# A change to a kernel

A Trainium2 kernel in raw Bass. Each change is traced through the code before it is run; then its result is given, and at the end why.

## The inputs

From the reference program:

~~~python
D_MODEL = 2048
BATCH = 1
SEQ = 256
DEPTH = 1
GRID_W = 64
CTX_LEN = 256
N_MIXERS = 3
N_MOD = 6
EPS = 1e-6
NEG_INF = -1e30
D_FF = 5632
FFN_CONV = 3
CHUNK = 128
A_WIDTH = 2 * D_MODEL
A_GROUPS = 16
NA_HEADS = 16
NA_HEAD_DIM = D_MODEL // NA_HEADS
NA_KH_MAX = 8
NA_KW = 16
RNN_WIDTH = D_MODEL
RNN_HEADS = 16
RNN_HEAD_DIM = RNN_WIDTH // RNN_HEADS
RNN_CONV = 4
RG_C = 8.0
N_A_LAYERS = (DEPTH + N_MIXERS - 1) // N_MIXERS
N_B_LAYERS = (DEPTH + N_MIXERS - 2) // N_MIXERS
N_C_LAYERS = (DEPTH + N_MIXERS - 3) // N_MIXERS
DEPTH_2 = 2
CHUNK_2 = 64
N_META = 16
ROPE_THETA = 500000.0
NORM_EPS = 1e-5
N_A_LAYERS_2 = DEPTH_2 // 2
N_B_LAYERS_2 = DEPTH_2 - N_A_LAYERS_2
A_HEADS = 8
A_HEAD_DIM = D_MODEL // (2 * A_HEADS)
A_ROT = A_HEAD_DIM // 4
A_QBLOCK = 128
B_HEAD_DIM = 64
B_Q_HEADS = D_MODEL // B_HEAD_DIM
B_KV_HEADS = 4
B_GROUP = B_Q_HEADS // B_KV_HEADS
B_ROT = B_HEAD_DIM // 4
WINDOW = 128
WINDOW_CHUNKS = WINDOW // CHUNK_2
_drawn_inputs = setup_inputs
def setup_inputs(seed=0):
    out = dict(first_inputs(seed))
    for name, value in second_inputs(seed + 1).items():
        if name != "x":
            out[name + "_2"] = value
    return out
def setup_inputs(seed=0):
    import zlib
    import numpy as np
    out = dict(_drawn_inputs(seed))
    spreads = {}
    factors = {'ffn_conv_b': 3.44,
     'a_norm_2': 3.418,
     'a_lambda_q2_2': 3.05,
     'a_subln_2': 6.989,
     'kv_norm_2': 8.0,
     'b_norm_2': 8.0,
     'b_sinks_2': 8.0,
     'final_norm_2': 2.751}
    for name, (base, spread) in spreads.items():
        noise = np.random.default_rng([zlib.crc32(name.encode()), seed]).standard_normal(out[name].shape)
        drawn = base * np.exp(spread * noise) if base else spread * noise
        out[name] = jnp.asarray(drawn.astype(out[name].dtype))
    for name, factor in factors.items():
        out[name] = (out[name] * factor).astype(out[name].dtype)
    return out
~~~

## The kernel

This version passes the check below. Parts that the changes do not touch are left out, as marked.

~~~python
from contextlib import ExitStack
import concourse.bass as bass
from concourse import mybir
F32 = mybir.dt.float32
F32R = mybir.dt.float32r
ALU = mybir.AluOpType
ACT = mybir.ActivationFunctionType
AX = mybir.AxisListType
P = 128
D = 2048
T = 256
NM = 16
L = T + NM
KT = D // P
# ... lines 15 to 22 left out
BLK = ((0, 128), (128, 16), (144, 128))
# ... lines 24 to 34 left out
G_GATE = G_A + 12
G_AOUT = G_GATE + 4
G_KV = G_AOUT + 4
G_B = G_KV + 1
# ... lines 39 to 57 left out
KB = 1024
BASE = 16512
O_RAW, O_HI, O_LO = BASE, BASE + 32 * KB, BASE + 48 * KB
O_XT = BASE + 64 * KB
O_V = BASE + 98 * KB
O_W = BASE + 130 * KB
O_ACC = BASE + 164 * KB
O_H = BASE + 180 * KB
O_ADA = BASE + 196 * KB
O_S = BASE + 204 * KB
def at(G, t):
    return G + t // 8, t % 8
# ... lines 70 to 77 left out
F_PART_AT = {10: (0, 0, 64), 16: (1, 1, 64), 17: (0, 2, 80), 22: (2, 3, 64), 23: (1, 4, 80), 28: (3, 5, 64),
# ... lines 79 to 81 left out
B_SCALE = (52, 53, 54)
Y_TURN_AT = (11, 19, 27, 33)
B_TURN_AT = (13, 21, 29, 35)
B_IN_AT = {}
# ... lines 86 to 91 stand in the diff
    return x[:, c0:c0 + 2 * (P + NM)].rearrange("p (b q) -> p b q", q=P + NM)[:, :, 0:P]
def tiles_at(t, first):
    return range(6) if t == first else range(2 * t - 4, 2 * t - 2) if 4 < t < 10 else ()
class Own:
    def __init__(self, eng, sem, base=0):
        self.eng, self.sem, self.base, self.n = eng, sem, base, 0
# ... lines 98 to 101 left out
def units_before(G):
    return 8 * G - 64
def program(nc, a, out):
    with ExitStack() as ctx:
        sems = {}
        def sem(name):
            if name not in sems:
                sems[name] = ctx.enter_context(nc.semaphore(name))
            return sems[name]
        def place(name, shape, off, dt=F32):
            return nc.alloc_sbuf_tensor_at(name, shape, dt, offset=off)
        raw = place("raw", [P, 4, 2, 2, 512], O_RAW)
        rawv = place("rawv", [P, 4, D], O_RAW)
        whi = place("whi", [P, 4, 2, 512], O_HI, F32R)
        wlo = place("wlo", [P, 4, 2, 512], O_LO, F32R)
        xth = place("xth", [P, KT, T], O_XT, F32R)
        xtl = place("xtl", [P, KT, T], O_XT + 17408, F32R)
        xmh_ = place("xmh_", [P, KT * L + NM], O_XT, F32R)
        xml_ = place("xml_", [P, KT * L + NM], O_XT + 17408, F32R)
        xmh, xml = (x[:, 0:KT * L].rearrange("p (k q) -> p k q", q=L) for x in (xmh_, xml_))
        v = place("v", [P, 8, 2, 512], O_V)
        ush = place("ush", [P, 32, T], O_V, F32R)
        usl = place("usl", [P, 32, T], O_W, F32R)
# ... lines 125 to 143 left out
        dg = place("dg", [P, 3, P], O_V + 21 * KB)
# ... lines 145 to 177 left out
        tabB = place("tabB", [P, 2, L], O_V + 8704)
# ... lines 179 to 185 left out
        rb_b = place("rb_b", [P, 2, P], O_ACC + 12 * KB)
# ... lines 187 to 195 left out
        ident = place("ident", [P, P], O_S)
        ones = place("ones", [P, P], O_S + 512)
        cols = place("cols", [P, 114], O_S + 1024)
# ... lines 199 to 214 left out
        ps = ctx.enter_context(nc.psum_tensor("ps", [P, 8, 512], F32))
        C_C, C_G0, C_G1, C_AN, C_KVN, C_BN = (slice(16 * i, 16 * i + 16) for i in range(6))
        C_BS, C_SUB = 96, 112
        ld = [sem(f"slab{i}_loaded") for i in range(4)]
        ada_used = sem("ada01_used")
        hi_ready, lo_ready, unit_used = sem("hi_ready"), sem("lo_ready"), sem("unit_used")
# ... lines 221 to 231 left out
        def _(sp):
            def slab(G, q, w, k, col):
                if isinstance(G, int) and G == G_IN:
                    sp.wait_ge(ada_used, 4 * (G - 1) + q + 1)
                else:
                    sp.wait_ge(lo_ready, units_before(G) - 8 + 2 * q + 2)
                dst = raw[:, q].rearrange("p u k n -> p (u k) n")
                sp.dma_start(dst, tiles(w)[k][:, :, bass.ds(col, 512)]).then_inc(ld[q], 16)
# ... lines 240 to 243 left out
            for j in range(2):
                for i0, loop in (((0, False), (1, True)) if j == 0 else ((0, True),)):
                    def four(i):
                        for q in range(4):
# ... lines 248 to 250 left out
                            sp.dma_start(rawv[:, q], src).then_inc(ld[q], 16)
# ... lines 252 to 294 left out
        def _(pool):
            pool.memset(ident[:, :], 0.0).then_inc(sem("pool_own"), 1)
            pool.memset(ones[:, :], 1.0).then_inc(sem("const_ready"), 1)
# ... lines 298 to 321 left out
            def rsqrt(name, cin, cout, w, scale, eps, parts=P):
                x, y = st[0:parts, cin:cin + w], st[0:parts, cout:cout + w]
                pool.tensor_scalar(x, x, scale, eps, ALU.mult, ALU.add).then_inc(sem("rs1"), 1)
# ... lines 325 to 342 left out
            pool.wait_ge(sem("dg"), DG_AT["n2"])
# ... lines 344 to 374 left out
        def _(act):
            def load(dst, src, name):
                act.dma_start(dst, src).then_inc(sem(name), 16)
            def cast(G, r, first=False):
                if r % 2 == 0:
                    act.wait_ge(ld[r // 2], G * 16 + 16)
# ... lines 381 to 394 stand in the diff
                    if b:
                        act.wait_ge(sem("ss_" + name), b)
                    act.activation(junk[0:w, :], src, ACT.Square,
                                   accum_out=st[0:w, cin + b:cin + b + 1]).then_inc(sem("ss_" + name), 1)
            def part(name, n, srcs, i, col=64):
                nb = len(srcs)
                for b, src in enumerate(srcs):
# ... lines 402 to 407 left out
                    act.activation(junk_out, src[:, bass.ds(n * 512, 512)].rearrange("p (o n) -> p o n", o=1),
                                   ACT.Square, accum_out=st[0:w, bass.ds(n * nb + (col + b), 1)])\
                       .then_inc(sem("part"), 1)
            def spread(name, t, dests, first=4):
                for k in tiles_at(t, first):
                    act.wait_ge(sem("nt"), TILES0[name] + k + 1)
                    for e, (n, xh, gain, shift) in enumerate(dests):
# ... lines 415 to 418 left out
                        if shift is None:
                            hi = act.activation(dst, src, ACT.Copy, scale=gain[:, k:k + 1])
                        else:
                            if k > 1:
                                act.wait_ge(sem("nl"), TILES0[name] + k - 1)
                            act.activation(ntmp[:, k % 2, 0:n], src, ACT.Identity, bias=shift[:, k:k + 1],
                                           scale=gain[:, k:k + 1])
                            hi = act.activation(dst, src, ACT.Identity, bias=shift[:, k:k + 1], scale=gain[:, k:k + 1])
                        hi.then_inc(sem("nh"), 1)
# ... lines 428 to 439 left out
            def v_out(c, par):
                act.wait_ge(unit_used, c * 8 + 8)
# ... lines 442 to 467 left out
            def u_out(c, par):
                act.wait_ge(unit_used, c * 8 + 72)
# ... lines 470 to 478 left out
            def u_chunk(c, par, first=False, last=False):
                for r in range(8):
# ... lines 481 to 492 left out
                    if r == 6:
                        act.wait_ge(sem("ws_turned"), c + 1)
                        act.wait_ge(sem("rs"), RS_AT["v"])
                        for tok in range(2):
                            act.activation(wsc[:, tok].rearrange("p g q -> p (g q)"), ps[:, 6, 0:256], ACT.Copy,
                                           scale=st[:, 12 + tok:13 + tok]).then_inc(sem("wsc_ready"), 1)
# ... lines 499 to 537 left out
            def taps(y, bank, blk, fsem):
                for n in range(4):
                    act.activation(y[:, n], ps[:, bank + n, 0:T], ACT.Identity, bias=cw[:, 3, bass.ds(blk + n, 1)],
                                   scale=cw[:, 1, bass.ds(blk + n, 1)]).then_inc(sem(fsem), 1)
            def value_out(F):
                act.wait_ge(unit_used, units_of(F) + 16)
                taps(yv, 4, F * 4 + 44, "yv_ready")
            def h_out(F, f):
                act.wait_ge(sem("hs_done"), F + 1)
                act.activation(hth[:, bass.ds(f * 4, 4), :], hs[:, :, :], ACT.Copy).then_inc(sem("hth_ready"), 1)
            def a_in(t):
                if t in F_PART_AT:
                    n, i, col = F_PART_AT[t]
# ... lines 551 to 555 left out
                if t - 4 in A_TURN_AT:
                    k = A_TURN_AT.index(t - 4)
                    act.wait_ge(sem("nt"), TILES0["a"] + k + 1)
                    act.activation(token_cols(xmh_, k * L), token_cols(ps[:, 4 + k % 3, :], 0), ACT.Copy, scale=again[:, k:k + 1])\
                       .then_inc(sem("nh"), 1)
                if t == 14:
                    act.wait_ge(sem("meta_gained"), 1)
                    act.activation(xmh[:, :, P:P + NM], mt[:, :, :], ACT.Copy).then_inc(sem("meta_high"), 1)
            for p, ((f0, nf), (gu, gd)) in enumerate(zip(FPARTS, G_FFN)):
                ubase = units_before(gu) - 16 * f0
                units_of = lambda F, ub=ubase: F * 16 + ub
                def pair(f, first=False):
                    F = f + f0
                    for t in range(16):
# ... lines 570 to 573 left out
                        if t == 11:
                            act.wait_ge(unit_used, units_of(F) + 8)
# ... lines 576 to 611 left out
            def banks_out(n, G, func, dst, done):
                for c in range(4):
                    if c < 3:
                        act.wait_ge(bank_done, n * 3 + (c + 1))
                    else:
                        act.wait_ge(unit_used, units_before(G))
# ... lines 618 to 636 left out
            def group_act(j, t, before=True):
                if t == 1:
# ... lines 639 to 641 left out
                    act.activation(qt[:, :, :], qs[:, :, :], ACT.Copy).then_inc(sem("qk_moved"), 1)
                    act.activation(kt_[:, :, :], ks[:, :, :], ACT.Copy).then_inc(sem("qk_moved"), 1)
# ... lines 644 to 652 left out
            def heads(j, items=True, before=True):
                for t in range(24):
# ... lines 655 to 668 left out
                    cast(*at(G_A + j * 3, t))
# ... lines 670 to 674 left out
            def gate_out(g):
                for c in range(4):
                    act.wait_ge(sem("bank_read"), (12 + g) * 4 + (c + 1))
                    act.activation(gth[:, c, :], g2[:, c, :], ACT.Tanh, scale=0.5).then_inc(sem("gth_ready"), 1)
            def oth_out(g):
                act.wait_ge(sem("g_prod"), g + 1)
                act.activation(oth[:, 4 * g:4 * g + 4, :], g2[:, :, :], ACT.Copy).then_inc(sem("oth_ready"), 1)
            for t in range(40):
# ... lines 683 to 691 left out
                cast(*at(G_GATE, t))
            def y_out(j):
                banks_out(16 + j, G_AOUT + (j + 1), ACT.Copy, yt, "bank_read")
            for t in range(8, 40):
                if t % 8 == 3:
                    y_out(t // 8 - 1)
                if t in B_PART_AT:
                    j = B_PART_AT.index(t)
                    act.wait_ge(sem("y_added"), 3 * j + 3)
# ... lines 701 to 714 stand in the diff
                    act.wait_ge(sem("b_max"), n + 1)
                    act.activation(st[:, 136:140], st[:, 132:136], ACT.Exp).then_inc(sem("b_sexp"), 1)
                    for i in range(4):
                        act.activation(eb_[:, i, 0:nk], sb_[:, i, 0:nk], ACT.Exp, bias=st[:, 128 + i:129 + i],
                                       accum_out=st[:, 140 + i:141 + i]).then_inc(sem("b_exp"), 1)
                for n in quads(t, 6):
                    act.wait_ge(sem("b_wturned"), n + 1)
                    for kb in range(2 + n // 2 % 2):
                        w = BLK[kb][1]
                        cp = act.activation(wtb[0:w, kb], ps[0:w, TURN_BANK[kb], :].rearrange("p (i q) -> p i q", q=P),
                                            ACT.Copy)
                    cp.then_inc(sem("b_wt"), 1)
                for n in quads(t, 7):
# ... lines 728 to 730 left out
                    act.activation(rr[:, :, :], ps[:, 2, 256:512].rearrange("p (k q) -> p k q", q=P),
                                   ACT.Copy).then_inc(sem("rr_ready"), 1)
            def pair_out(n, func, dst, done):
                for tok in range(2):
                    if tok == 0:
                        act.wait_ge(sem("pair_done"), n + 1)
                    else:
                        act.wait_ge(unit_used, units_before(G_B + n + 1))
                    r = B_SCALE[2 * tok]
                    act.activation(dst[:, tok, :], ps[:, tok + (4 if n == 0 else 0), :], func, scale=st[:, r:r + 1])\
                       .then_inc(sem(done), 1)
            def gate_out(j):
                for b in range(2):
# ... lines 744 to 749 stand in the diff
                    act.wait_ge(unit_used, units_before(G_KV + 1))
                    act.activation(kk[:, :, :], ps[:, 0:4, 0:L], ACT.Copy).then_inc(sem("kk_raw"), 1)
                    load(tabq[:, :, :, :], a["tab_q"], "tabq_loaded")
                    load(sinkb[:, :], a["b_sinks_2"].broadcast_to([P, 32]), "tabq_loaded")
# ... lines 754 to 760 stand in the diff
                if t % 8 == 3 and t > 8:
                    n = t // 8 - 1
                    if n < 4:
                        act.wait_ge(sem("kd_ready"), 64)
                        pair_out(n, ACT.Copy, qx, "pair_read")
# ... lines 766 to 768 left out
                if t - 4 in Q_TURN_AT:
                    j = Q_TURN_AT.index(t - 4)
                    act.wait_ge(sem("q_turned"), j + 1)
                    for tok in range(2):
                        cp = act.activation(qtb[:, j, :, tok * P:tok * P + P],
                                            ps[:, 5 + tok, :].rearrange("p (k q) -> p k q", q=P), ACT.Copy)
                    cp.then_inc(sem("qtb_ready"), 1)
                if t % 8 == 6 and t > 40:
                    j = t // 8 - 5
# ... lines 778 to 788 stand in the diff
                    if r == 5:
                        act.wait_ge(sem("resid_b"), j * 2)
                        part("z", j - 1, [h[:, 0], h[:, 1]], j - 1)
                    cast(G_BOUT + j, r)
            act.wait_ge(sem("resid_b"), 8)
            part("z", 3, [h[:, 0], h[:, 1]], 3)
        @block.vector
        def _(dve):
            def lo(G, r):
# ... lines 798 to 810 stand in the diff
                    dve.wait_ge(ada_step, k * 2 + (half - 1))
                y = acc[:, slot, half * 1024:half * 1024 + 1024]
                dve.scalar_tensor_tensor(out=y, in0=ada[:, half], scalar=ccol[:, bass.ds(kt, 1)], in1=y,
                                         op0=ALU.mult, op1=ALU.add).then_inc(ada_step, 1)
            def total(name, outs, col=64, end=None):
                nb = outs.shape[1]
                dve.wait_ge(sem("part"), PART_AT[name] + 4 * nb if end is None else end)
                dve.tensor_reduce(outs, st[:, col:col + 4 * nb].rearrange("p (n b) -> p b n", b=nb), AX.X,
                                  ALU.add).then_inc(sem("ss_" + ("a" if col == 80 else name)), 1)
            def diagonals(name, cols_widths):
                dve.wait_ge(sem("rs"), RS_AT[name])
                for i, (c, w) in enumerate(cols_widths):
                    d = dve.tensor_scalar(dg[0:w, i, 0:w], ident[0:w, 0:w], st[0:w, c:c + 1], None, ALU.mult)
                d.then_inc(sem("dg"), 1)
            def spread(name, t, dests, first=4):
                m = len(dests)
                for k in tiles_at(t, first):
                    dve.wait_ge(sem("nh"), TILES0[name] + m * (k + 1))
                    for e, (n, xh, xl, gain, shift) in enumerate(dests):
# ... lines 830 to 833 left out
                        if shift is None:
                            low = dve.scalar_tensor_tensor(out=dst, in0=src, scalar=gain[:, k:k + 1], in1=hi,
                                                           op0=ALU.mult, op1=ALU.subtract)
                        else:
                            low = dve.tensor_tensor(dst, ntmp[:, k % 2, 0:n], hi, ALU.subtract)
                        low.then_inc(sem("nl"), 1)
            own = Own(dve, sem("dve_own"))
            dve.wait_ge(sem("ccol_ready"), 1)
            for j in range(2):
                def four(i, j):
                    for q in range(4):
                        dve.wait_ge(ld[q], i * 16 + (64 * j + 16))
# ... lines 846 to 858 left out
                if j == 0:
# ... lines 860 to 862 left out
                    dve.tensor_tensor(again[:, :], fcol[:, :], cols[:, C_AN], ALU.mult).then_inc(sem("cols_ready"), 1)
# ... lines 864 to 898 left out
            def us_lo(c):
                dve.wait_ge(sem("ush_ready"), c * 2 + 2)
                for tok in range(2):
                    dve.tensor_tensor(usl[:, bass.ds(c * 4, 4), tok * P:tok * P + P],
                                      ps[:, 6 + tok, :].rearrange("p (k q) -> p k q", q=P),
                                      ush[:, bass.ds(c * 4, 4), tok * P:tok * P + P].bitcast(F32),
                                      ALU.subtract).then_inc(sem("usl_ready"), 1)
# ... lines 906 to 934 left out
            for n in range(4):
                for t in range(16):
# ... lines 937 to 954 left out
                    if n and t == 3:
                        dve.wait_ge(unit_used, units_before(G_OUT) + 16 * n)
# ... lines 957 to 966 left out
            dve.wait_ge(unit_used, units_before(G_OUT + 8))
# ... lines 968 to 978 left out
            def side_taps(y, bank, blk, ysem, F, done):
# ... lines 980 to 995 left out
            def h_lo(F, f):
                dve.wait_ge(sem("hth_ready"), F + 1)
                dve.tensor_tensor(htl[:, bass.ds(f * 4, 4), :], hs[:, :, :], hth[:, bass.ds(f * 4, 4), :].bitcast(F32),
                                  ALU.subtract).then_inc(sem("htl_ready"), 1)
# ... lines 1000 to 1005 left out
            def a_in(t):
                if t in GAINED_AT:
                    gained(*GAINED_AT[t])
                if t - 4 in A_TURN_AT:
                    k = A_TURN_AT.index(t - 4)
                    dve.wait_ge(sem("nh"), TILES0["a"] + k + 1)
                    dve.scalar_tensor_tensor(out=token_cols(xml_, k * L), in0=token_cols(ps[:, 4 + k % 3, :], 0),
                                             scalar=again[:, k:k + 1], in1=token_cols(xmh_, k * L).bitcast(F32),
                                             op0=ALU.mult, op1=ALU.subtract).then_inc(sem("nl"), 1)
# ... lines 1015 to 1019 left out
                if t == 16:
                    dve.wait_ge(sem("meta_high"), 1)
                    dve.tensor_tensor(xml[:, :, P:P + NM], mt[:, :, :], xmh[:, :, P:P + NM].bitcast(F32),
                                      ALU.subtract).then_inc(sem("meta_low"), 1)
            for p, ((f0, nf), (gu, gd)) in enumerate(zip(FPARTS, G_FFN)):
                def pair(f, first=False):
                    F = f + f0
                    for t in range(16):
                        if first and p and t == 3:
                            dve.wait_ge(unit_used, units_before(gu))
# ... lines 1030 to 1050 left out
                for t in range(8 * nf):
# ... lines 1052 to 1056 left out
                    if n and r == 3:
                        dve.wait_ge(unit_used, units_before(gd) + 2 * nf * n)
# ... lines 1059 to 1066 left out
            def a_setup(t):
                if t == 3:
                    dve.wait_ge(unit_used, units_before(G_A))
# ... lines 1070 to 1098 left out
            def scaled_out(n, G, dst):
                for c in range(4):
                    if c < 3:
                        dve.wait_ge(bank_done, n * 3 + (c + 1))
                    else:
                        dve.wait_ge(unit_used, units_before(G))
# ... lines 1105 to 1119 left out
            def item_dve(t, j, items=True, before=True):
# ... lines 1121 to 1148 left out
                for i, back in due(t, 10, items, before):
                    c0, w = BLK[i % 3]
# ... lines 1151 to 1185 left out
            def otl_out(g):
                dve.wait_ge(sem("oth_ready"), g + 1)
                dve.tensor_tensor(otl[:, 4 * g:4 * g + 4, :], g2[:, :, :], oth[:, 4 * g:4 * g + 4, :].bitcast(F32),
                                  ALU.subtract).then_inc(sem("g_done"), 1)
            for t in range(40):
# ... lines 1191 to 1205 left out
                lo(*at(G_GATE, t))
            dve.wait_ge(sem("x2_ready"), 2)
            def y_add(j):
                dve.wait_ge(sem("y_turned"), j + 1)
                for b, (c0, w) in enumerate(BLK):
# ... lines 1211 to 1213 left out
            own4 = Own(dve, sem("dve_own_b"))
            for t in range(8, 40):
                if t in Y_ADD_AT:
# ... lines 1217 to 1238 stand in the diff
                own4(dve.tensor_tensor(kt1[:, :, :], kk[:, 0:2, :], tabB[:, 0:1, :].broadcast_to([P, 2, L]), ALU.mult))
                dve.wait_ge(sem("rotb"), 1)
                own4(dve.tensor_tensor(kt2[:, :, :], ps[:, 2:4, 0:L], tabB[:, 1:2, :].broadcast_to([P, 2, L]), ALU.mult))
                dve.tensor_tensor(kk[:, 0:2, :], kt1[:, :, :], kt2[:, :, :], ALU.add).then_inc(sem("kk_ready"), 1)
                dve.wait_ge(sem("tabq_loaded"), 32)
            qv = qx[:, :, :].rearrange("p t (h d) -> p t h d", d=BH)
            def quad_dve(t):
                for n in quads(t, 4):
# ... lines 1247 to 1252 left out
                    own6(dve.scalar_tensor_tensor(out=s, in0=ps[:, 4:8, 0:nk], scalar=BH ** -0.5,
                                                  in1=maskB[:, tok:tok + 1, 0:nk].broadcast_to([P, 4, nk]),
# ... lines 1255 to 1258 left out
                    dve.tensor_tensor(st[:, 132:136], sink, st[:, 124:128], ALU.subtract).then_inc(sem("b_max"), 1)
                for n in quads(t, 5):
# ... lines 1261 to 1266 left out
                    own6(dve.reciprocal(rb[:, :, :], st[:, 144:148].unsqueeze(2).broadcast_to([P, 4, BH])))
# ... lines 1268 to 1276 left out
            def rope_q(j, tok):
                own5 = Own(dve, sem("qrope_own"), j * 6 + tok * 3)
                own5(dve.tensor_tensor(rta[:, :, :], qv[:, tok, :, 0:16],
                                       tabq[:, tok, 0:1, :].broadcast_to([P, 8, 16]), ALU.mult))
                dve.tensor_tensor(rtb[:, :, 0:8], qv[:, tok, :, 8:16],
                                  tabq[:, tok, 1:2, 0:8].broadcast_to([P, 8, 8]), ALU.mult)
                own5(dve.tensor_tensor(rtb[:, :, 8:16], qv[:, tok, :, 0:8],
                                       tabq[:, tok, 1:2, 8:16].broadcast_to([P, 8, 8]), ALU.mult))
                own5(dve.tensor_tensor(qv[:, tok, :, 0:16], rta[:, :, :], rtb[:, :, :], ALU.add))
            def gb(j):
                if j:
                    dve.wait_ge(sem("obh_ready"), j)
                for b in range(2):
                    if b == 0:
                        dve.wait_ge(sem("pair_done"), j + 5)
                    else:
                        dve.wait_ge(unit_used, units_before(G_B + j + 5))
                    dve.tensor_tensor(gb2[:, b, :].rearrange("p (c q) -> p c q", q=T),
                                      ps[:, b, :].rearrange("p (c q) -> p c q", q=T),
                                      rb_b[:, :, :].rearrange("p (o b) q -> p o (b q)", o=1).broadcast_to([P, 2, T]),
# ... lines 1297 to 1302 left out
            def gb_times(j):
                dve.wait_ge(sem("gb_silu"), j * 2 + 2)
                dve.wait_ge(sem("b_o"), 4 * j + 4)
                y = gb2[:, :, :].rearrange("p b (c q) -> p (b c) q", q=T)
                dve.tensor_tensor(y, y, ob[:, 4 * j:4 * j + 4, :], ALU.mult).then_inc(sem("gb_prod"), 1)
            def ob_lo(j):
                dve.wait_ge(sem("obh_ready"), j + 1)
                dve.scalar_tensor_tensor(
                    out=obl[:, 4 * j:4 * j + 4, :], in0=gb2[:, :, :].rearrange("p b (c q) -> p (b c) q", q=T), scalar=0.5,
# ... lines 1312 to 1317 stand in the diff
                    token_factors()
                if t == 7:
                    rope_k()
                n = t // 8 - 1
# ... lines 1322 to 1330 left out
                    quad_dve(t)
                if n >= 4 and t % 8 == 4:
                    gb_silu(n - 4)
# ... lines 1334 to 1344 stand in the diff
                        dve.wait_ge(unit_used, units_before(G_BOUT + j))
                        residual(j - 1, (j - 1) % 2, None, "resid_b", 0)
                    lo(G_BOUT + j, r)
            dve.wait_ge(unit_used, units_before(G_BOUT + 4))
# ... lines 1349 to 1356 left out
        def _(pe):
            def tok_unit(G, r, xh, xl, k0, bank, first, last, chunk=None, step=P):
                pe.wait_ge(lo_ready, units_before(G) + (r + 1))
                for tok in range(2):
                    if first and chunk and chunk > 1:
                        pe.wait_ge(sem("pair_read"), chunk * 2 + tok - 1)
                    for i in range(2):
                        xs = [x[:, k0 + i, tok * step:tok * step + P] for x in (xh, xl)]
                        for n, (x, w) in enumerate(((0, whi), (0, wlo), (1, whi))):
                            mm = pe.matmul(ps[:, bank + tok, :], xs[x], w[:, r % 4, i, :],
# ... lines 1367 to 1369 left out
                mm.then_inc(unit_used, 1)
            def chan_unit(G, r, xh, xl, n_tok, bank, first, last, chunk=None, counted=False, resid=None):
                pe.wait_ge(lo_ready, units_before(G) + (r + 1))
                for c in range(4):
# ... lines 1374 to 1377 left out
                    for i in range(2):
                        ws = [w[:, r % 4, i, c * P:c * P + P] for w in (whi, wlo)]
                        for n, (w, x) in enumerate(((0, xh), (0, xl), (1, xh))):
                            mm = pe.matmul(ps[:, bank + c, 0:n_tok], ws[w], x[:, 2 * r + i, 0:n_tok],
# ... lines 1382 to 1384 left out
                mm.then_inc(unit_used, 1)
            def turned_tile(name, k):
                if k == 0:
                    pe.wait_ge(sem("dg"), DG_AT[name])
                steps = 1 + (name == "b")
                if k >= 4:
                    pe.wait_ge(sem("nl" if name in "ab" else "nh"), TILES0[name] + steps * (k - 3))
# ... lines 1392 to 1398 left out
            def normed(name, r):
# ... lines 1400 to 1402 left out
                pe.wait_ge(sem("nl"), TILES0[name] + (1 + (name == "b")) * (2 * r + 2))
# ... lines 1404 to 1418 left out
            pe.transpose(ps[:, 2, 0:16], crows[:, :], ident[0:16, 0:16]).then_inc(sem("c_turned"), 1)
            pe.wait_ge(sem("rows_loaded"), 16 * 9)
            pe.transpose(ps[:, 0, 0:96], rows[0:96, 0, :], ident[0:96, 0:96])
            pe.transpose(ps[:, 0, 96:130], rows[0:34, 1, :], ident[0:34, 0:34]).then_inc(sem("cols_turned"), 1)
# ... lines 1423 to 1515 left out
            def turned_a(t):
                if t in A_TURN_AT:
                    k = A_TURN_AT.index(t)
                    pe.wait_ge(sem("resid_f"), 18 + k // 4 * 2)
                    if k >= 3:
                        pe.wait_ge(sem("nl"), TILES0["a"] + k - 2)
# ... lines 1522 to 1569 left out
            def item_pe(t, j, items=True, before=True):
# ... lines 1571 to 1601 left out
                for i, back in due(t, 0, items, before):
# ... lines 1603 to 1606 left out
                    for e in range(2):
                        mm = pe.matmul(ps[:, 4 + e, 0:nk], qt[:, 2 * pair + e, c0:c0 + P],
                                       kt_[:, 2 * pair + e, k0:k0 + nk], start=True, stop=True)
                    mm.then_inc(sem("a_scores"), 1)
            def heads(j, items=True, before=True):
                for t in range(24):
# ... lines 1613 to 1615 left out
                    if not items and t < 8:
                        pe.wait_ge(sem("nl"), TILES0["a"] + 2 * t + 2)
                    if not items and t == 14:
                        pe.wait_ge(sem("nlam"), 1)
                        pe.matmul(ps[:, 7, 0:1], ones[0:1, :], st[0:1, 119:120], start=True, stop=True)
                        pe.wait_ge(sem("dg"), DG_AT["a"])
                        for d, (c0, w) in enumerate(BLK):
                            mm = pe.matmul(ps[:, 5, c0:c0 + w], ones[0:w, :], dg[0:w, d, 0:w], start=True, stop=True)
                        mm.then_inc(sem("rb_turned"), 1)
                    chunk = None if isinstance(j, int) and j * 3 + t // 8 == 0 else j * 3 + t // 8
                    chan_unit(*at(G_A + j * 3, t), xmh, xml, L, 0, t % 8 == 0, t % 8 == 7, chunk, True,
# ... lines 1627 to 1633 left out
            for t in range(40):
# ... lines 1635 to 1638 left out
                if t < 32:
                    chan_unit(*at(G_GATE, t), xmh, xml, L, 0, t % 8 == 0, t % 8 == 7, 12 + t // 8, True)
                else:
                    if t % 2 == 0:
                        pe.wait_ge(sem("g_done"), (t - 32) // 2 + 1)
                    chan_unit(*at(G_GATE, t), oth, otl, L, 0, t % 8 == 0, t % 8 == 7, 12 + t // 8, True)
            def y_turn(j):
                if not isinstance(j, int) or j:
                    pe.wait_ge(sem("y_added"), j * 3)
                pe.wait_ge(sem("bank_read"), j * 4 + 68)
                for b, (c0, w) in enumerate(BLK):
# ... lines 1650 to 1655 stand in the diff
                    pe.wait_ge(sem("nl"), TILES0["b"] + 4 * j)
                    y_turn(j)
                if t in B_TURN_AT:
                    j = B_TURN_AT.index(t)
                    pe.wait_ge(sem("y_added"), 3 * j + 3)
                    pe.wait_ge(sem("nl"), TILES0["b"] + 4 * j)
                    for k in range(4 * j, 4 * j + 4):
                        for src, c0, w in ((h[:, 0], 0, P), (hm[:, :], P, NM), (h[:, 1], P + NM, P)):
                            mm = pe.transpose(ps[:, 4 + k % 4, c0:c0 + w], src[0:w, k * P:k * P + P], ident[0:w, 0:w])
                    mm.then_inc(sem("nt"), 4)
                if t < 32:
# ... lines 1667 to 1677 stand in the diff
                pe.wait_ge(sem("tabB_loaded"), 32)
                for i in range(2):
                    mm = pe.matmul(ps[:, 2 + i, 0:L], rotB[:, :], kk[:, i, :], start=True, stop=True)
# ... lines 1681 to 1687 stand in the diff
            def quad_pe(t):
                for n in quads(t, 2):
                    tok = n // 2 % 2
                    if n:
                        pe.wait_ge(sem("b_o"), n)
                    pe.wait_ge(sem("b_exp"), n * 4 + 4)
                    for kb in range(2 + tok):
                        kc, w = BLK[kb]
                        for i in range(4):
                            mm = pe.transpose(ps[0:w, TURN_BANK[kb], i * P:i * P + P], eb_[:, i, kc:kc + w], ident[:, :])
                    mm.then_inc(sem("b_wturned"), 1)
                for n in quads(t, 3):
# ... lines 1700 to 1708 left out
                    for k in range(2):
                        mm = pe.matmul(ps[:, 2, 256 + k * P:256 + k * P + P],
                                       rb[:, 2 * k:2 * k + 2, :].rearrange("p e d -> p (e d)"), ident[:, :],
# ... lines 1712 to 1722 left out
            def gate_unit(t):
                chunk, r = t // 8, t % 8
                pe.wait_ge(lo_ready, units_before(G_B) + (t + 1))
                for c in range(4):
                    if r == 0 and c % 2 == 0:
                        pe.wait_ge(sem("pair_read"), chunk * 2 + c // 2 - 1)
                    y = ps[:, c // 2, c % 2 * T:c % 2 * T + T].rearrange("p (b q) -> p b q", q=P)
                    for i in range(2):
                        ws = [w[:, r % 4, i, c * P:c * P + P] for w in (whi, wlo)]
                        for n, (w, x) in enumerate(((0, xmh_), (0, xml_), (1, xmh_))):
                            mm = pe.matmul(y, ws[w], token_cols(x, (2 * r + i) * L), start=r + c % 2 + i + n == 0,
# ... lines 1734 to 1736 left out
                mm.then_inc(unit_used, 1)
            def turn(src, done):
                for tok in range(2):
                    for i in range(4):
# ... lines 1741 to 1750 stand in the diff
                if t == Q_TURN_AT[0]:
                    pe.wait_ge(sem("kk_ready"), 1)
                    pe.wait_ge(sem("vb_ready"), 1)
                quad_pe(t)
# ... lines 1755 to 1759 left out
                elif t < 64:
                    tok_unit(*at(G_B, t), xmh, xml, 2 * (t % 8), 0 if t > 7 else 4, t % 8 == 0, t % 8 == 7, t // 8, P + NM)
                else:
                    if t % 2 == 0:
                        pe.wait_ge(sem("obl_ready"), t % 8 // 2 + 1)
                    tok_unit(*at(G_B, t), obh, obl, 2 * (t % 8), 0, t % 8 == 0, t % 8 == 7, t // 8)
# ... lines 1766 to 1774 left out
def rope_constants():
# ... lines 1776 to 1795 left out
    for i, b in enumerate(XB):
        c0 = BLK[b][0]
# ... lines 1798 to 1814 left out
~~~

## The check

Each version is built for the chip and then run in the instruction-level simulator with its race detector on. The run must end, and the outputs must be finite and agree with the reference within bounds. A version can fail by a data race, a semaphore race, a deadlock, NaN or inf, wrong values, a read of memory that it has not written, or a refusal by the build. The simulator fills memory that was never written with NaN and refuses most reads of bytes that still belong to an earlier tile.

## Change 1, to the kernel above

~~~diff
--- before.py
+++ after.py
@@ -86,6 +86,7 @@
 for _j, _t in enumerate(B_TURN_AT):
     _t += 3 + (_j < 3)
     B_IN_AT[_t], B_IN_AT[_t + 1] = (4 * _j, 4 * _j + 1), (4 * _j + 2, 4 * _j + 3)
+B_AGAIN_AT = {r + 1: (2 * r, 2 * r + 1) for r in range(8)}
 Y_ADD_AT = (14, 22, 30, 36)
 B_PART_AT = (15, 23, 31, 37)
 def token_cols(x, c0):
@@ -381,14 +382,6 @@
                 if not first:
                     act.wait_ge(unit_used, units_before(G) + (r - 3))
                 act.activation(whi[:, r % 4], raw[:, r // 2, r % 2], ACT.Copy).then_inc(hi_ready, 1)
-            def cast_gained(G, r, gain):
-                if r % 2 == 0:
-                    act.wait_ge(ld[r // 2], G * 16 + 16)
-                act.wait_ge(unit_used, units_before(G) + (r - 3))
-                for i in range(2):
-                    c = act.activation(whi[:, r % 4, i], raw[:, r // 2, r % 2, i], ACT.Copy,
-                                       scale=gain[:, 2 * r + i:2 * r + i + 1])
-                c.then_inc(hi_ready, 1)
             def sums(name, srcs, cin):
                 for b, src in enumerate(srcs):
                     w = src.shape[0]
@@ -701,14 +694,12 @@
                     part("b", j, [h[:, 0], hm[0:NM], h[:, 1]], j)
                 for k in B_IN_AT.get(t, ()):
                     act.wait_ge(sem("nt"), TILES0["b"] + k // 4 * 4 + 4)
-                    act.activation(xmh[:, k, :], ps[:, 4 + k % 4, 0:L], ACT.Copy).then_inc(sem("nh"), 1)
+                    act.activation(xmh[:, k, :], ps[:, 4 + k % 4, 0:L], ACT.Copy, scale=cols[:, 64 + k:65 + k])\
+                       .then_inc(sem("nh"), 1)
                 if t == 36:
                     load(tabB[:, :, :], a["tab_b"], "tabB_loaded")
                     load(rotB[:, :], a["rot_b"], "tabB_loaded")
-                if t < 32:
-                    cast(*at(G_AOUT, t))
-                else:
-                    cast_gained(G_KV, t - 32, cols[:, C_KVN])
+                cast(*at(G_AOUT, t))
             def quad_act(t):
                 for n in quads(t, 4):
                     nk = (144, L)[n // 2 % 2]
@@ -744,6 +735,11 @@
                     act.wait_ge(sem("pair_read"), 2 * j + 8 + b + 1)
                     act.activation(gb1[:, b, :], gb2[:, b, :], ACT.Tanh, scale=0.5).then_inc(sem("gb_ready"), 1)
             for t in range(72):
+                for k in B_AGAIN_AT.get(t, ()):
+                    act.wait_ge(sem("turned_again"), k // 2 + 1)
+                    act.activation(token_cols(xmh_, k * L),
+                                   ps[:, 6 + k // 2 % 2, k % 2 * T:k % 2 * T + T].rearrange("p (b q) -> p b q", q=P),
+                                   ACT.Copy, scale=cols[:, 80 + k:81 + k]).then_inc(sem("bxh_ready"), 1)
                 if t == 0:
                     act.wait_ge(sem("rs"), RS_AT["b"])
                 if t == 3:
@@ -754,7 +750,7 @@
                 if t == 7:
                     act.wait_ge(sem("vb_turned"), 1)
                     for b, (c0, w) in enumerate(BLK):
-                        bank, col = ((6, 0), (6, 256), (7, 0))[b]
+                        bank, col = ((1, 0), (1, 256), (0, 0))[b]
                         r = B_SCALE[b]
                         cp = act.activation(vb[0:w, b, :], ps[0:w, bank, col:col + 256], ACT.Copy, scale=st[0:w, r:r + 1])
                     cp.then_inc(sem("vb_ready"), 1)
@@ -778,11 +774,7 @@
                     act.wait_ge(sem("gb_prod"), j + 1)
                     act.activation(obh[:, 4 * j:4 * j + 4, :], gb2[:, :, :].rearrange("p b (c q) -> p (b c) q", q=T),
                                    ACT.Copy, scale=0.5).then_inc(sem("obh_ready"), 1)
-                if t < 64:
-                    G, r = at(G_B, t)
-                    cast_gained(G, r, cols[:, C_BN])
-                else:
-                    cast(*at(G_B, t))
+                cast(*at(G_B, t))
             load(bcastz[:, :], a["final_norm_2"].rearrange("(o n) -> o n", o=1).broadcast_to([P, D]), "bcast_loaded")
             with act.Fori(1, 4) as j:
                 for r in range(8):
@@ -798,13 +790,6 @@
                 dve.wait_ge(hi_ready, units_before(G) + (r + 1))
                 dve.tensor_tensor(wlo[:, r % 4], raw[:, r // 2, r % 2], whi[:, r % 4].bitcast(F32),
                                   ALU.subtract).then_inc(lo_ready, 1)
-            def lo_gained(G, r, gain):
-                dve.wait_ge(hi_ready, units_before(G) + (r + 1))
-                for i in range(2):
-                    low = dve.scalar_tensor_tensor(out=wlo[:, r % 4, i], in0=raw[:, r // 2, r % 2, i],
-                                                   scalar=gain[:, 2 * r + i:2 * r + i + 1],
-                                                   in1=whi[:, r % 4, i].bitcast(F32), op0=ALU.mult, op1=ALU.subtract)
-                low.then_inc(lo_ready, 1)
             def ada_add(k, kt, half, slot):
                 dve.wait_ge(al[half], k * 16 + 16)
                 if not isinstance(k, int) or k:
@@ -1217,22 +1202,20 @@
                     y_add(Y_ADD_AT.index(t))
                 for k in B_IN_AT.get(t, ()):
                     dve.wait_ge(sem("nh"), TILES0["b"] + k + 1)
-                    dve.tensor_tensor(xml[:, k, :], ps[:, 4 + k % 4, 0:L], xmh[:, k, :].bitcast(F32), ALU.subtract)\
+                    dve.scalar_tensor_tensor(out=xml[:, k, :], in0=ps[:, 4 + k % 4, 0:L], scalar=cols[:, 64 + k:65 + k],
+                                             in1=xmh[:, k, :].bitcast(F32), op0=ALU.mult, op1=ALU.subtract)\
                        .then_inc(sem("nl"), 1)
                 if t == 33:
                     own4(dve.memset(maskB[:, :, :], 0.0))
                     for p0, p1, c0, c1, b in ((0, 64, 64, 128, 0), (0, 64, 208, L, 1), (64, 128, 0, 64, 1)):
                         own4(dve.memset(maskB[p0:p1, b, c0:c1], NEG))
-                if t < 32:
-                    lo(*at(G_AOUT, t))
-                else:
-                    lo_gained(G_KV, t - 32, cols[:, C_KVN])
+                lo(*at(G_AOUT, t))
             total("b", st[:, 48:51])
             def token_factors():
                 dve.wait_ge(sem("rb_spread"), 1)
                 dve.wait_ge(sem("tabB_loaded"), 32)
-                dve.tensor_copy(rb_b[:, :, :], token_cols(ps[:, 7, :], 0))
-                own4(dve.tensor_tensor(tabB[:, :, :], tabB[:, :, :], ps[:, 7:8, 0:L].broadcast_to([P, 2, L]), ALU.mult))
+                dve.tensor_copy(rb_b[:, :, :], token_cols(ps[:, 0, :], 0))
+                own4(dve.tensor_tensor(tabB[:, :, :], tabB[:, :, :], ps[:, 0:1, 0:L].broadcast_to([P, 2, L]), ALU.mult))
             def rope_k():
                 dve.wait_ge(sem("kk_raw"), 1)
                 dve.wait_ge(sem("tabB_loaded"), 32)
@@ -1312,6 +1295,13 @@
                     in1=obh[:, 4 * j:4 * j + 4, :].bitcast(F32), op0=ALU.mult, op1=ALU.subtract)\
                    .then_inc(sem("obl_ready"), 1)
             for t in range(72):
+                for k in B_AGAIN_AT.get(t, ()):
+                    dve.wait_ge(sem("bxh_ready"), k // 2 * 2 + 2)
+                    dve.scalar_tensor_tensor(
+                        out=token_cols(xml_, k * L),
+                        in0=ps[:, 6 + k // 2 % 2, k % 2 * T:k % 2 * T + T].rearrange("p (b q) -> p b q", q=P),
+                        scalar=cols[:, 80 + k:81 + k], in1=token_cols(xmh_, k * L).bitcast(F32),
+                        op0=ALU.mult, op1=ALU.subtract).then_inc(sem("bxl_ready"), 1)
                 if t == 2:
                     diagonals("b", ((52, P), (53, NM), (54, P)))
                 if t == 5:
@@ -1334,11 +1324,7 @@
                     gb_times(n - 4)
                 if t % 8 == 7 and t > 40:
                     ob_lo(t // 8 - 5)
-                if t < 64:
-                    G, r = at(G_B, t)
-                    lo_gained(G, r, cols[:, C_BN])
-                else:
-                    lo(*at(G_B, t))
+                lo(*at(G_B, t))
             for j in range(1, 4):
                 for r in range(8):
                     if r == 3:
@@ -1650,6 +1636,17 @@
                     for i in range(4):
                         mm = pe.transpose(ps[0:w, 4 + b, i * P:i * P + P], yt[:, i, c0:c0 + w], ident[:, :])
                 mm.then_inc(sem("y_turned"), 1)
+            def turn_again(t):
+                if 0 <= t + 3 < 8:
+                    r = t + 3
+                    pe.wait_ge(sem("nl"), 64)
+                    if r > 1:
+                        pe.wait_ge(sem("bxl_ready"), 2 * r - 2)
+                    for k in (2 * r, 2 * r + 1):
+                        for b in range(2):
+                            c0 = k % 2 * T + b * P
+                            mm = pe.transpose(ps[:, 6 + r % 2, c0:c0 + P], h[:, b, k * P:k * P + P], ident[:, :])
+                    mm.then_inc(sem("turned_again"), 1)
             for t in range(8, 40):
                 if t in Y_TURN_AT:
                     j = Y_TURN_AT.index(t)
@@ -1667,11 +1664,13 @@
                     chan_unit(*at(G_AOUT, t), oth, otl, L, 0, t % 8 == 0, t % 8 == 7, t // 8 + 16, True)
                 else:
                     pe.wait_ge(sem("nl"), TILES0["b"] + 2 * (t - 32) + 2)
+                    turn_again(t - 40)
                     chan_unit(G_KV, t - 32, xmh, xml, L, 0, t == 32, t == 39, 20)
             def spread_factors():
+                pe.wait_ge(sem("kk_raw"), 1)
                 pe.wait_ge(sem("dg"), DG_AT["b"])
                 for d, (c0, w) in enumerate(BLK):
-                    mm = pe.matmul(ps[:, 7, c0:c0 + w], ones[0:w, :], dg[0:w, d, 0:w], start=True, stop=True)
+                    mm = pe.matmul(ps[:, 0, c0:c0 + w], ones[0:w, :], dg[0:w, d, 0:w], start=True, stop=True)
                 mm.then_inc(sem("rb_spread"), 1)
             def kv_turn():
                 pe.wait_ge(sem("kk_raw"), 1)
@@ -1681,7 +1680,7 @@
                 mm.then_inc(sem("rotb"), 1)
                 pe.wait_ge(sem("dve_own_b"), 5)
                 for b, (c0, w) in enumerate(BLK):
-                    bank, col = ((6, 0), (6, 256), (7, 0))[b]
+                    bank, col = ((1, 0), (1, 256), (0, 0))[b]
                     for i in range(2):
                         mm = pe.transpose(ps[0:w, bank, col + i * P:col + i * P + P], kk[:, 2 + i, c0:c0 + w], ident[:, :])
                 mm.then_inc(sem("vb_turned"), 1)
@@ -1741,10 +1740,15 @@
                         mm = pe.transpose(ps[:, 5 + tok, i * P:i * P + P], src[:, tok, i * P:i * P + P], ident[:, :])
                 mm.then_inc(sem(done), 1)
             for t in range(72):
+                turn_again(t)
+                if t < 8:
+                    pe.wait_ge(sem("bxl_ready"), 2 * t + 2)
                 if t == 1:
                     spread_factors()
                 if t == 3:
                     kv_turn()
+                if t == 8:
+                    pe.wait_ge(sem("vb_ready"), 1)
                 if t == QUAD_AT[0]:
                     pe.wait_ge(sem("vb_ready"), 1)
                     pe.wait_ge(sem("kd_ready"), 64)
~~~

### Trace

1. Hunks in order.
 - `B_AGAIN_AT` = {1:(0,1), ..., 8:(14,15)}.
 - ACT: `cast_gained` goes. B_IN copies take scale `cols[:, 64+k]`. G_KV uses plain `cast`. At t=1..8, gained copies go from banks 6/7 into `xmh_` (`bxh_ready`). `vb` is read from banks 1, 1, 0. G_B uses plain `cast`.
 - DVE: `lo_gained` goes. `xml` becomes gain*ps - hi. `token_factors` reads bank 0. At t=1..8, `xml_` is written (`bxl_ready`). Plain `lo` is used.
 - PE: `turn_again` transposes `h` into banks 6/7 (`turned_again`). `spread_factors` waits `kk_raw` and uses bank 0. V transposes use banks 1, 1, 0. There are waits on `bxl_ready` and, at t=8, on `vb_ready`.

2. Indices of the gains. `C_C, C_G0, C_G1, C_AN, C_KVN, C_BN = (slice(16 * i, 16 * i + 16) ...)` gives C_KVN = 64:80 and C_BN = 80:96. `64 + k` and `80 + k` therefore name the gain of channel tile k. The old weight gain used `2 * r + i`, which is the same tile as in `x[:, 2 * r + i, ...]`. Moving a per-channel factor from weight to activation keeps the product. Both engines already read these columns in the old code.

3. Plain `cast(*at(G_AOUT, t))` for t=32..39: `at` gives G_AOUT+4 = G_KV and r=0..7. For G_B at t=0..63, `at` is as before. Increment counts of `hi_ready` and `lo_ready` stay at one per unit. Closed.

4. Which channels need which gain? KV reads all 272 columns with the KV gain. G_B reads `tok*step` with step 144, so columns 0:128 and 144:272, or `token_cols`. The rewrite covers `token_cols(xmh_, k * L)`, the same two blocks. Meta columns keep the KV gain, and G_B does not read them. For k=15 the slice ends at 15*272+288 = 4368 = 16*272+16, the allocated width.

5. `turn_again` by hand. In the earlier loop its argument is t-40, so t=37, 38, 39 give r=0, 1, 2. In the last loop t=0..4 give r=3..7. That makes eight increments, and ACT waits for 1..8. For r=0, k=0 fills bank 6 columns 0:256 and k=1 fills 256:512. The readers use `k % 2 * T` and `6 + k // 2 % 2`, which match. Both sides have shape [P,2,128].

6. Does r=0 at t=37 overwrite B_IN data in banks 6/7? B_IN for j=3 sits at t=38 and 39 (35+3), tiles 12..15, banks 4..7. PE waits `nl` >= 64. At t=39 the neighbouring wait is TILES0["b"]+16. The table is left out; four norms of 16 tiles each would make 64 the final count, but the printed lines do not prove it. With 64 as the end count, all B_IN reads are done before bank 6 is written.

7. Can PE at t=37 wait for `nl` from ACT and DVE at t=39? PE has finished KV units r=0..4, so `unit_used` is units_before(G_KV)+5. ACT before its t=39 B_IN needs cast r=6, which waits +3. DVE needs only `hi_ready` and `nh`. The transposes for tiles 12..15 were issued at PE t=35. No cycle.

8. PE at t=39, r=2, waits `bxl_ready` >= 2, from DVE t=1 of the next loop. ACT first waits `rs` for b. That follows `total("b")`, which follows `part` at ACT t=37 and `y_added` from DVE t=36. Cast(G_B,0) needs KV units 0..4. ACT t=1 needs `turned_again` 1, and PE gave that at t=37. ACT then runs tiles 0,1 and DVE follows. Cast(G_B,1) needs KV units to r=5 and cast(G_B,2) to r=6; PE has completed both. No cycle.

9. PE t=0, r=3: `bxl_ready` >= 4 from DVE t=2, fed by ACT t=2 with `turned_again` 2 from t=38. PE t=1, r=4: >= 6 from DVE t=3, fed by ACT t=3 with `turned_again` 3 from t=39. Then `spread_factors` waits `kk_raw`, which ACT t=3 gives once all KV units are counted; PE issued the last of those at t=39. The `dg` increment comes at DVE t=2. No cycle.

10. PE t=3, r=6: >= 10 from DVE t=5, whose tile work stands before `token_factors`. ACT t=5 needs `turned_again` 5 (PE t=1) and, for its earlier cast r=4, unit 0. `kv_turn` then needs `dve_own_b` >= 5: four memsets at t=33 plus one in `token_factors`, which needs `rb_spread` from PE t=1. Reached.

11. PE t=4, r=7: >= 12 from DVE t=6, fed by ACT t=6 with `turned_again` 6 from PE t=2. PE t=7 waits 16 from DVE t=8. DVE t=7 `rope_k` needs `rotb` (PE t=3) and `tabq_loaded`. ACT t=8 needs `turned_again` 8 (PE t=4), and its cast r=7 needs unit 3 done. ACT t=7 needs `vb_turned` from PE t=3. No cycle.

12. WAR on `xmh_`/`xml_`: ACT overwrites tiles 0,1 after `turned_again` 1. PE issued that after KV unit r=4. The Trainium skill's page "TensorE: Matmul & The Clock Gate" states that matmuls complete in program order, so units 0..4 have read. Tiles 4,5 come after unit 6. RAW: PE unit t waits `bxl_ready` >= 2t+2, covering tiles 0..2t+1; DVE waited on `bxh_ready` for both tiles of the pair, so the high part is covered too.

13. Reuse of banks 6/7: r waits 2r-2, so pair r-2, in the same bank, has been read by DVE, which itself waited for ACT. The Trainium skill's PSUM page makes simultaneous use of one bank by two engines an error. ACT and DVE are serial on a bank through `bxh_ready` = 2r+2, and PE writes the other bank. Later users of 4:8 follow PE t=7, where 16 has been awaited.

14. Banks 0 and 1. `spread_factors` writes bank 0 after `kk_raw`, so ACT's read of banks 0:4 is over. V transposes in bank 0 follow `dve_own_b` 5, after both DVE reads in queue order. Bank 1 was last read by the same `kk_raw` copy. Does chunk 1 at t=8 write banks 0/1 over V? `tok_unit` waits on `pair_read` only for chunk > 1, but `if t == 8: pe.wait_ge(sem("vb_ready"), 1)` closes it. G_B t<8 uses banks 4 and 5, so no accumulation shares a cleared bank.

15. Is `h` stable? The B_TURN at 35 waited `y_added` 12, the last additions. The next visible writer is `residual` after G_BOUT. The source rows are the same as in the first transposes.

16. Legality: `scalar_tensor_tensor` has one PSUM tensor input and one SBUF input with an SBUF [P,1] scalar. GpSimd is not involved. Transposes are fp32 of 128x128.

17. Weighing. No fault follows from the printed lines. The riskiest access is the first write of bank 6 at PE t=37, closed by `pe.wait_ge(sem("nl"), 64)` if TILES0["b"] is 48. A smaller final count would hang, and a larger base would leave a race. The overwrite of `xmh_` during KV closes by matmul order before `turned_again`. The forecast is a pass.

Verdict before the run: it passes the check (chance of passing: 85 in 100).

### Result

The version passed the check.

## Why change 1 passed

A near version failed with a data race:

~~~text
PsumBankConflict: PSUM bank conflict (core 0): DVE READ(ps) and the earlier Activation READ(ps) both use PSUM bank 6, partitions 0-31, and nothing orders them: the earlier instruction is Activation instruction #1211 and engine DVE is only synchronized with Activation instructions through #1210.
Prior Instruction I-4417 : ACT Activation wait:S[turned_again]>=1 out=[dt.float32r@xmh__55_set+272:[[4368, 128], [144, 2], [1, 128]]] in=[dt.float32@ps_set+3328:[[4096, 128], [1, 256]], 0, dt.float32@cols_133_set+81:[[114, 128], [1, 1]], 0] func=ActivationFunctionType.Copy  update:S[bxh_ready]++1
[cut]
~~~

From that version to this one:

~~~diff
--- before.py
+++ after.py
@@ -1297,5 +1297,5 @@
             for t in range(72):
                 for k in B_AGAIN_AT.get(t, ()):
-                    dve.wait_ge(sem("bxh_ready"), k + 1)
+                    dve.wait_ge(sem("bxh_ready"), k // 2 * 2 + 2)
                     dve.scalar_tensor_tensor(
                         out=token_cols(xml_, k * L),
~~~

The weak place is that two channel tiles share one PSUM bank. ACT reads `ps[:, 6 + k // 2 % 2, k % 2 * T:k % 2 * T + T]` for k=0 and then k=1. DVE reads the same slices to form the low parts.

In the near version DVE waited for `k + 1`. At k=0 that is 1, which is met when ACT has finished tile 0 only. The named ACT instruction #1211 reads `ps_set+3328`, which is 6*512+256, with gain `cols_133_set+81` and output offset 272. It is therefore tile 1, in the upper half of bank 6. DVE was synchronized only through #1210, likely ACT's tile 0 copy. The DVE instruction is not printed; it is likely the k=0 `scalar_tensor_tensor`.

The columns are disjoint, yet the bank is the same. The rule comes from the message and from the Trainium skill's page "PSUM — Partial Sum Buffer": two engines on one bank and quadrant collide, reads against reads included.

`k // 2 * 2 + 2` makes DVE wait for 2 at k=0 and k=1, and for 16 at k=14 and k=15, so ACT has left the bank. ACT's next pair uses the other bank. PE refills a bank only after `bxl_ready` reaches `2 * r - 2`.

On a chip. No chip run of this version is shown, and a pass in the simulator leaves that open.

The trace in hindsight. The forecast was right. Step 13 decided it: ACT and DVE are "serial on a bank through `bxh_ready` = 2r+2", the very wait that the near version lacked. Step 6 rested on the left-out `TILES0` table and guessed that 64 is the final `nl` count. The pass shows that 64 is reached and that the detector saw no unordered access to bank 6 at that point; it does not print the base. Steps 7 to 11 found no wait cycle, and the run ended. Step 15 spoke only for printed writers of `h`; the values agreed.

To carry over. When two engines read tiles packed into one PSUM bank, check that the second engine's wait counts every read of that bank by the first, not only the read of its own columns.
